# A change to a kernel

A Trainium2 kernel in Tile for eight cores. Each change is traced through the code before it is run; then its result is given, and at the end why.

## The inputs

From the reference program:

~~~python
D_MODEL = 1024
BATCH = 1
SEQ = 512
DEPTH = 2
CHUNK = 64
N_A_LAYERS = DEPTH // 2
N_B_LAYERS = DEPTH - N_A_LAYERS
EPS = 1e-6
RET_HEADS = 4
RET_DK = D_MODEL // RET_HEADS
RET_DV = 2 * RET_DK
RET_QK = RET_HEADS * RET_DK
RET_V = RET_HEADS * RET_DV
RET_IN = 2 * RET_QK + 2 * RET_V
ROPE_BASE = 10000.0
DIFF_HEAD_DIM = 64
DIFF_HEADS = D_MODEL // (2 * DIFF_HEAD_DIM)
DIFF_QK = DIFF_HEADS * 2 * DIFF_HEAD_DIM
DIFF_V = DIFF_HEADS * 2 * DIFF_HEAD_DIM
Q_BLOCK = 128
N_GROUPS = 4
EXPERTS_PER_GROUP = 4
N_EXPERTS = N_GROUPS * EXPERTS_PER_GROUP
TOP_K_IN_GROUP = 2
EXPERT_HIDDEN = D_MODEL
ROUTE_BLOCK = 128
kernel_name = 'yoco_retention_diffattn_hmoe_adaln'
_drawn_inputs = setup_float32
def setup_float32(seed: int = 0) -> dict:
    key = jax.random.key(0)
    ks = jax.random.split(key, 32)
    f32 = jnp.float32
    D = D_MODEL
    def nrm(k, shape, fan_in):
        return jax.random.normal(k, shape, f32) * (fan_in ** -0.5)
    def gain(k, shape):
        return 1.0 + 0.02 * jax.random.normal(k, shape, f32)
    def small(k, shape):
        return 0.01 * jax.random.normal(k, shape, f32)
    return {
        'x': jax.random.normal(ks[0], (BATCH, SEQ, D), f32),
        'c': jax.random.normal(ks[1], (BATCH, D), f32),
        'ada_w': nrm(ks[2], (DEPTH, D, 6 * D), D),
        'ada_b': small(ks[3], (DEPTH, 6 * D)),
        'norm_mix': gain(ks[4], (DEPTH, D)),
        'norm_ffn': gain(ks[5], (DEPTH, D)),
        'ret_w_in': nrm(ks[6], (N_A_LAYERS, D, RET_IN), D),
        'ret_gn': gain(ks[7], (N_A_LAYERS, RET_V)),
        'ret_w_out': nrm(ks[8], (N_A_LAYERS, RET_V, D), RET_V),
        'kv_ada_w': nrm(ks[9], (D, 2 * D), D),
        'kv_ada_b': small(ks[10], (2 * D,)),
        'kv_norm': gain(ks[11], (D,)),
        'kv_w': nrm(ks[12], (D, DIFF_QK + DIFF_V), D),
        'k_norm': gain(ks[13], (DIFF_HEAD_DIM,)),
        'diff_w_q': nrm(ks[14], (N_B_LAYERS, D, DIFF_QK), D),
        'q_norm': gain(ks[15], (N_B_LAYERS, DIFF_HEAD_DIM)),
        'diff_lam': 0.1 * jax.random.normal(ks[16], (N_B_LAYERS, 4, DIFF_HEAD_DIM), f32),
        'diff_subln': gain(ks[17], (N_B_LAYERS, 2 * DIFF_HEAD_DIM)),
        'diff_w_out': nrm(ks[18], (N_B_LAYERS, DIFF_V, D), DIFF_V),
        'moe_w_group': nrm(ks[19], (DEPTH, D, N_GROUPS), D),
        'moe_b_group': small(ks[20], (DEPTH, N_GROUPS)),
        'moe_w_expert': nrm(ks[21], (DEPTH, D, N_EXPERTS), D),
        'moe_b_expert': small(ks[22], (DEPTH, N_EXPERTS)),
        'moe_w1': nrm(ks[23], (DEPTH, N_EXPERTS, D, EXPERT_HIDDEN), D),
        'moe_w3': nrm(ks[24], (DEPTH, N_EXPERTS, D, EXPERT_HIDDEN), D),
        'moe_w2': nrm(ks[25], (DEPTH, N_EXPERTS, EXPERT_HIDDEN, D), EXPERT_HIDDEN),
    }
def setup_float32(seed=0):
    import zlib
    import numpy as np
    out = dict(_drawn_inputs(seed))
    spreads = {}
    factors = {'kv_ada_b': 3.821,
     'kv_norm': 6.432,
     'k_norm': 6.265,
     'q_norm': 8.0,
     'diff_lam': 2.876,
     'diff_subln': 4.726,
     'moe_b_group': 3.62,
     'moe_b_expert': 3.964}
    for name, (base, spread) in spreads.items():
        noise = np.random.default_rng([zlib.crc32(name.encode()), seed]).standard_normal(out[name].shape)
        drawn = base * np.exp(spread * noise) if base else spread * noise
        out[name] = jnp.asarray(drawn.astype(out[name].dtype))
    for name, factor in factors.items():
        out[name] = (out[name] * factor).astype(out[name].dtype)
    return out
def setup_inputs():
    return {k: jnp.asarray(v).astype(jnp.bfloat16) for k, v in setup_float32(0).items()}
~~~

## The kernel

This version passes the check below. Parts that the changes do not touch are left out, as marked.

~~~python
import math
import numpy as np
from concourse import mybir
import concourse.bass as bass
from concourse.kernels.custom_comms import mesh
G = [list(range(8))]
F32 = mybir.dt.float32
F16 = mybir.dt.float16
BF = mybir.dt.bfloat16
ALU = mybir.AluOpType
ACT = mybir.ActivationFunctionType
AX = mybir.AxisListType
EPS = 1e-6
D = 1024
T = 512
LI = 0.8 - 0.6 * math.exp(-0.3)
# ... lines 17 to 31 left out
def kernel(tc, ins, outs):
# ... lines 33 to 38 left out
    blk = np.zeros((128, 128), np.float32)
# ... lines 40 to 51 left out
    pid = nc.sync.partition_id()
    head = (pid >> 1) & 3
    V, S, PE, GP, SY = nc.vector, nc.scalar, nc.tensor, nc.gpsimd, nc.sync
    from contextlib import ExitStack
    es = ExitStack()
    K = es.enter_context(tc.sbuf_pool(name="K", bufs=1))
# ... lines 58 to 62 left out
    SY.dma_start(out=crow[:], in_=ins["c"][0].rearrange("(k p) -> k p", p=128))
    id32 = K.tile([128, 128], F32, name="id32")
    S.dma_start(out=id32[:], in_=id_d[:, :])
    W = {}
    WN = ["w1a", "w3a", "w1b", "w3b", "w2a", "w2b"]
    def wtile(nm, l):
        W[nm] = K.tile([128, 8, D], BF, name=nm + l, tag=nm)
        return W[nm]
    vh = pid & 1
    def wload(nm, l):
        src = ins["moe_" + nm[:2]]
        t = W[nm][:].rearrange("p k f -> p (k f)").rearrange("p (g f) -> p g f", g=2)
        for gg in range(2):
            e = head + 4 * (gg + (2 if nm[2] == "b" else 0))
            for q in range(2):
                if nm[1] == "2":
                    SY.dma_start(out=t[:, gg, 2048 * q:2048 * q + 2048].rearrange("p (k f) -> p k f", k=2),
                                 in_=src[l, bass.ds(e, 1), bass.ds(vh * 512 + 256 * q, 256), :].rearrange("a (k p) f -> p (a k) f", p=128))
                else:
                    SY.dma_start(out=t[:, gg, 2048 * q:2048 * q + 2048].rearrange("p (k f) -> p k f", k=4),
                                 in_=src[l, bass.ds(e, 1), 512 * q:512 * q + 512, bass.ds(vh * 512, 512)].rearrange("a (k p) f -> p (a k) f", p=128))
# ... lines 84 to 89 left out
    E1f = E1[:].rearrange("p k f -> p (k f)")
    wq, wk, wv, wg = (E1f[:, i * 2048:(i + 1) * 2048].rearrange("p (k f) -> p k f", k=8) for i in range(4))
    wB1 = wtile("w3b", "e")
    ada_w, ada_b = ins["ada_w"], ins["ada_b"]
    awv = [ada_w[l].rearrange("(k p) f -> p k f", p=128) for l in range(2)]
    kvav = ins["kv_ada_w"].rearrange("(k p) f -> p k f", p=128)
    SY.dma_start(out=wA, in_=awv[0][:, :, bass.ds(pid * 256, 256)])
    bA = K.tile([2, 128], BF, name="bA")
    SY.dma_start(out=bA[:], in_=ada_b[0:1, bass.ds(pid * 256, 256)].rearrange("a (j p) -> (a j) p", p=128))
    xs = K.tile([128, 4, D], BF, name="xs", tag="hk")
    for c in range(4):
        SY.dma_start(out=xs[:, c, :], in_=ins["x"][0, c * 128:(c + 1) * 128, :])
# ... lines 102 to 107 stand in the diff
    cos, sin, dec = E3[:, 4, :], E3[:, 5, :], E3[:, 6, :]
    id16 = K.tile([128, 128], F16, name="id16")
    V.tensor_copy(id16[:], id32[:])
    one1 = K.tile([1, 128], F32, name="one1")
    V.memset(one1[:], 1.0)
    mh = K.tile([128, 1], F32, name="mh")
    V.memset(mh[:], -0.5)
    epsc = K.tile([128, 1], F32, name="epsc")
    V.memset(epsc[:], EPS)
# ... lines 117 to 120 left out
    SAB = K.tile([128, 240], F16, name="SAB")
    V.memset(SAB[:], 0.0)
    def warm(n, out, rhs):
        for _ in range(n):
            PE.matmul(out, wz[:], rhs, start=True, stop=True)
    onesb = K.tile([128, 128], BF, name="onesb")
    V.memset(onesb[:], 1.0)
    def rsq(t, n):
        V.tensor_scalar(t, t, 1.0 / n, EPS, ALU.mult, ALU.add)
        GP.tensor_tensor(t, t, mh[0:t.shape[0], :].to_broadcast(list(t.shape)), ALU.pow)
    xcur = K.tile([128, T], F32, name="xcur")
    I16 = mybir.dt.int16
    pouti = K.tile([128, 4, 1026], I16, name="pout")
    pout = pouti[:].bitcast(F16)
    def a2a(dst, src):
        mesh.tile_mesh_alltoall_device(tc, dst, src, "R (S p) c f -> S (R p) c f", sizes=dict(c=4, p=16), replica_groups=G)
    def a2a_y(dst, src):
        mesh.tile_mesh_alltoall_device(tc, dst, src, "R (S p) c f -> S (c p) R f", sizes=dict(c=4, p=16), replica_groups=G)
    def ag(dst, src):
        mesh.tile_mesh_allgather_device(tc, dst, src, "R (h p) f -> S (R p) h f", sizes=dict(h=8, p=16), replica_groups=G)
    def ag_w(dst, src):
        mesh.tile_mesh_allgather_device(tc, dst, src, "R (c p) f -> S (R p) c f", sizes=dict(c=4, p=16), replica_groups=G)
    def own_rstd(nm, x, junk, pf):
        ss = K.tile([128, 1], F32, name=nm)
        S.activation(junk, x, ACT.Square, accum_out=ss[:])
        PE.matmul(pf, fold32, ss[:], start=True, stop=True)
        V.tensor_scalar(ss[:], pf, EPS, None, ALU.add)
# ... lines 148 to 176 stand in the diff
        S.copy(hT32[:].rearrange("p k t -> p (k t)"), pt)
        V.scalar_tensor_tensor(hw, xa, ss[:], rows[("sh2", l)][:], ALU.mult, ALU.add)
        hall = K.tile([128, 8, T], F16, name="hall%d" % l, tag="x16")
        ag(hall[:], hw)
        wr32, br32 = RC[l]
        pl = pw_[0:64, 0:20]
        for k in range(8):
            PE.matmul(pl, hT32[:, k % 4, 64 * (k // 4):64 * (k // 4) + 64], wr32[:, k, :], start=(k == 0), stop=(k == 7))
        lg = K.tile([64, 20], F32, name="lg%d" % l)
# ... lines 186 to 191 stand in the diff
    hT = K.tile([128, 8, T], F16, name="hT", tag="hT")
    colA = K.tile([128, 16], F32, name="colA")
    nmT = K.tile([128, 8], F32, name="nmT")
    a1 = K.tile([128, 8], F32, name="a1")
    ada0 = DR.tile([8, 4, 128], F32, name="ada0")
    ada1 = DR.tile([8, 8, 128], F32, name="ada1")
    def ada(AP, wt, bt, nb, tg):
# ... lines 199 to 203 left out
        V.tensor_reduce(ac[:], pa[:], AX.X, ALU.add)
        pr = AP.tile([nb, 128], F32, name="pr", tag=tg)
        PE.transpose(pr[:], ac[:], id32[:])
        rw = (K if nb == 8 else R).tile([nb, 128], F32, name="rw%d" % nb)
        V.tensor_tensor(rw[:], pr[:], bt[:], ALU.add)
        return rw
    with tc.psum_pool(name="AP", bufs=1) as AP:
        ca = R.tile([8, 128], F32, name="ca")
# ... lines 212 to 215 left out
        V.tensor_tensor(cT[:, :, 1], pc[:], cT[:, :, 0], ALU.subtract)
        rA = ada(AP, wA, bA, 2, "pa")
        gA = R.tile([16, 128], F32, name="gA")
        mesh.tile_mesh_allgather_device(tc, gA[:], rA[:], "R j f -> S (R j) f", replica_groups=G)
        nm32 = R.tile([8, 128], F32, name="nm32")
        V.tensor_copy(nm32[:], nmr[:])
        pn = AP.tile([128, 8], F32, name="pn", tag="pc")
        PE.transpose(pn[:], nm32[:], id32[0:8, 0:8])
        V.tensor_copy(nmT[:], pn[:])
        ss = K.tile([128, 4], F32, name="ss")
        for c in range(4):
            jk = R.tile([128, D], F32, name="jk", tag=("sT", "o2")[c % 2])
            if c % 2:
# ... lines 229 to 240 stand in the diff
        pts = []
        for k in range(8):
            if k % 2 == 0:
                pt2 = AP.tile([128, 2, T], F16, name="pt%d" % k)
            for c in range(4):
                PE.transpose(pt2[:, k % 2, c * 128:(c + 1) * 128], x16[:, c, k * 128:(k + 1) * 128], id16[:])
            pts.append(pt2[:, k % 2, :])
        pg = AP.tile([128, 16], F32, name="pg", tag="pc")
        PE.transpose(pg[:], gA[:], id32[0:16, 0:16])
        V.tensor_copy(colA[:], pg[:])
# ... lines 251 to 257 stand in the diff
        pwm = AP.tile([128, T], F32, name="pwm", tag="pa")
        warm(5, pwm[:], hT[:, 0, :])
    rows = {}
    def load_row(l, n, dep=None):
        i = ["g1", "sh2", "sc2", "g2"].index(n)
        if (n, l) in (("g1", 0), ("g2", 0), ("g2", 1)):
            t = K.tile([128, D], F32, name="%s_%d" % (n, l), tag="g")
# ... lines 265 to 288 left out
                                 in_=ada1[r, j:j + n_, :].rearrange("j f -> (j f)").partition_broadcast(64))
                    b += n_
        rows[(n, l)] = t
        if n == "sc2":
            nf = K.tile([128, T], BF, name="nf%d" % l, tag="nf")
            for h in range(2):
# ... lines 295 to 303 stand in the diff
    GP.tensor_copy(wv[0:16, 0, 0:4], gA[:, 0:4])
    GP.tensor_copy(wg[0:16, 0, 0:4], gA[:, 0:4])
    SY.dma_start(out=cos, in_=cos_d[:, :])
    SY.dma_start(out=sin, in_=sin_d[:, :])
    SY.dma_start(out=wv, in_=win[:, :, bass.ds(pid * 256 + 2048, 256)])
    SY.dma_start(out=wB0, in_=awv[0][:, :, bass.ds(pid * 512 + 2048, 512)])
    bB0 = K.tile([4, 128], BF, name="bB0")
    SY.dma_start(out=bB0[:], in_=ada_b[0:1, bass.ds(pid * 512 + 2048, 512)].rearrange("a (j p) -> (a j) p", p=128))
    SY.dma_start(out=wg, in_=win[:, :, bass.ds(pid * 256 + 4096, 256)])
    gnr = K.tile([2, 128], BF, name="gnr")
    SY.dma_start(out=gnr[:], in_=ins["ret_gn"][0:1, bass.ds(pid * 256, 256)].rearrange("a (j p) -> (a j) p", p=128))
    SY.dma_start(out=dec, in_=dec_d[bass.ds(head, 1), :, :].rearrange("a p f -> (a p) f"))
    SY.dma_start(out=wo, in_=ins["ret_w_out"][0, bass.ds(pid * 256, 256), :].rearrange("(j p) f -> p j f", p=128))
    bB1 = K.tile([8, 128], BF, name="bB1")
# ... lines 318 to 328 stand in the diff
            SY.dma_start(out=xo16[64 * h + 16 * c:64 * h + 16 * c + 16, :],
                         in_=ins["x"][0, bass.ds(pid * 16 + c * 128, 16), 512 * h:512 * h + 512])
# ... lines 331 to 336 stand in the diff
            SY.dma_start(out=wr[:, l, :, 4:20], in_=ins["moe_w_expert"][l].rearrange("(k p) f -> p k f", p=128))
# ... lines 338 to 350 stand in the diff
    router_consts()
# ... lines 352 to 362 stand in the diff
        pgn = RP.tile([128, 2], F32, name="pgn", tag="ss")
        PE.transpose(pgn[:], gn32[:], id32[0:2, 0:2])
        gnT = K.tile([128, 2], F32, name="gnT")
        V.tensor_copy(gnT[:], pgn[:])
        qk = {}
        for nm, w in (("q", wq), ("k", wk)):
            ps = []
            for j in range(2):
                p = RP.tile([128, T], F32, name="p%d" % j, tag="p%d" % j)
                for k in range(8):
                    PE.matmul(p[:], w[:, k, j * 128:(j + 1) * 128], hT[:, k, :], start=(k == 0), stop=(k == 7))
                ps.append(p)
            r = R.tile([128, 2, T], F16, name=nm + "r")
            t1, t2, t3, t4 = (E3[:, i, :] for i in range(4))
            V.tensor_tensor(t1, ps[0][:], cos, ALU.mult)
            V.tensor_tensor(t2, ps[1][:], sin, ALU.mult)
            GP.tensor_tensor(r[:, 0, :], t1, t2, ALU.subtract)
            V.tensor_tensor(t3, ps[1][:], cos, ALU.mult)
            V.tensor_tensor(t4, ps[0][:], sin, ALU.mult)
            GP.tensor_tensor(r[:, 1, :], t3, t4, ALU.add)
            qk[nm] = r
        rB0 = ada(RP, wB0, bB0, 4, "ss")
        mesh.tile_mesh_allgather_device(tc, ada0[:], rB0[:], "R j f -> S R j f", replica_groups=G)
        late_early_loads()
        v16 = R.tile([128, 4, 256], F16, name="v16")
# ... lines 388 to 403 left out
        for m in range(4):
            n = T - 128 * m
            p = RP.tile([128, T], F32, name="psc", tag="p2")
            for j in range(2):
                PE.matmul(p[:, 0:n], qk["k"][:, j, m * 128:(m + 1) * 128], qk["q"][:, j, m * 128:T], start=(j == 0), stop=(j == 1))
            V.tensor_tensor(sT[:, m, 0:n], p[:, 0:n], dec[:, 0:n], ALU.mult)
        yT = R.tile([128, 2, T], F16, name="yT", tag="kr")
        o2 = R.tile([128, 2, T], BF, name="o2")
        for j in range(2):
            p = RP.tile([128, T], F32, name="po", tag="p%d" % j)
            for m in range(4):
                PE.matmul(p[:, m * 128:T], v16[:, m, j * 128:(j + 1) * 128], sT[:, m, 0:T - 128 * m], start=(m == 0), stop=(m == 3))
            S.activation(o2[:, j, :], p[:], ACT.Square)
            V.scalar_tensor_tensor(yT[:, j, :], p[:], gnT[:, j:j + 1], gs[:, j, :], ALU.mult, ALU.mult)
        pss = RP.tile([128, 4], F32, name="pss", tag="ss")
# ... lines 419 to 421 left out
        V.tensor_copy(pouti[:, :, 1024:1026].bitcast(F32), pss[:].rearrange("p (c o) -> p c o", o=1))
        for c in range(4):
            for hf in range(2):
                p = RP.tile([128, T], F32, name="pw", tag="p%d" % hf)
                for j in range(2):
                    PE.matmul(p[:], yT[:, j, c * 128:(c + 1) * 128], wog[:, j, hf * 512:(hf + 1) * 512], start=(j == 0), stop=(j == 1))
                if hf == 0:
# ... lines 429 to 455 stand in the diff
        dg = K.tile([128, 4, 240], F16, name="dg")
        GP.memset(dg[:], 0.0)
        for h in range(4):
            V.tensor_scalar(dg[:, h, 112:128], SAB[:, 112:128], s4[:, h:h + 1], None, ALU.mult)
        for hf in range(2):
            for h in range(4):
                PE.matmul(pz[:], dg[:, h, 112 - 64 * hf - 16 * h:240 - 64 * hf - 16 * h], rb[:, h, hf * 512:(hf + 1) * 512], start=False, stop=(hf == 1 and h == 3))
        pf = RP.tile([128, 1], F32, name="pfm", tag="ss")
        pt_ = RP.tile([128, T], F32, name="ptm", tag="p1")
        pl_ = RP.tile([128, 20], F32, name="plm", tag="ss")
        hall0, lg0 = ffn_in(0, pz[:], pf[:], pt_[:], pl_, None, True)
# ... lines 467 to 469 left out
    def after_w0(dep):
        for nm in ("w1b", "w3b", "w2a", "w2b"):
            gate(wtile(nm, "0"), dep)
            wload(nm, 0)
    def mid0(dep):
# ... lines 475 to 477 left out
        mesh.tile_mesh_allgather_device(tc, ada1[:], rc[:], "R j f -> S R j f", replica_groups=G)
        env["L1"] = l1_prep(nc, ins, K, SY, V, S, PE, GP, ada1, id32, pid, blk, dep)
# ... lines 480 to 483 left out
    def after_w1(dep):
        for nm in ("w2a", "w2b"):
            gate(wtile(nm, "1"), dep)
            wload(nm, 1)
    env = dict(locals())
    moe(env, 0)
    wq, wk, wv, mc, qn32, _, mk, on, sub, nlam, l1_post = env["L1"]
    with tc.sbuf_pool(name="T1", bufs=1) as R, tc.psum_pool(name="QP", bufs=2) as RP:
# ... lines 492 to 498 stand in the diff
            if nm == "w2b":
                wo = wtile(nm, "o")
                gate(wo, x16[:, 0, 0:4])
                for q in range(4):
                    SY.dma_start(out=wo[:, 2 * q:2 * q + 2, :], in_=ins["diff_w_out"][0, 256 * q:256 * q + 256, :].rearrange("(k p) f -> p k f", p=128))
                continue
            t = wtile(nm, "1")
            gate(t, x16[:, 0, 0:4])
            wload(nm, 1)
        hT = K.tile([128, 8, T], F16, name="hT1", tag="hT")
        hk = K.tile([128, 8, T], F16, name="hk", tag="hk")
        for k in range(8):
            pt = RP.tile([128, T], F16, name="pt1", tag="p%d" % (k % 2))
            for c in range(4):
                PE.transpose(pt[:, c * 128:(c + 1) * 128], x16[:, (k // 4) * 4 + c, (k % 4) * 128:(k % 4 + 1) * 128], id16[:])
            if k in (1, 5):
                V.tensor_scalar(hk[:, k, :], pt[:], mc[:, 2, k:k + 1], mc[:, 3, k:k + 1], ALU.mult, ALU.add)
# ... lines 516 to 541 stand in the diff
            for k in range(8):
# ... lines 543 to 568 stand in the diff
            aT = R.tile([128, T], F16, name="aT", tag="aT", bufs=2)
            S.copy(aT[:, 0:n], pt[:, 0:n])
            po = RP.tile([128, 128], F32, name="po1", tag="p1")
            for j in range(i + 1):
# ... lines 573 to 594 stand in the diff
        for r in range(8):
            PE.transpose(pt[:, r, :], yb[:, r, :], id16[0:64, 0:64])
        V.tensor_copy(yT[:, :, 64:128], pt[:])
        p = RP.tile([128, T], F32, name="pz1", tag="p1")
# ... lines 599 to 605 stand in the diff
        pt_ = RP.tile([128, T], F32, name="ptm1", tag="p0")
        pl_ = RP.tile([128, 20], F32, name="plm1", tag="p2")
        env["hall1"], env["lg1"] = ffn_in(1, xcur[:], pf[:], pt_[:], pl_, None, False)
        load_row(1, "g2")
    moe(env, 1)
    ob = env["ob"]
    og = K.tile([128, 8, T], BF, name="og", tag="x16")
    ag(og[:], ob[:])
    for h in range(2):
        (SY, S)[h].dma_start(out=outs[0][0, :, h * T:(h + 1) * T].rearrange("(c q) d -> q c d", q=128), in_=og[:, 4 * h:4 * h + 4, :])
    es.close()
def l1_prep(nc, ins, K, SY, V, S, PE, GP, ada1, id32, pid, blk, dep):
    wq = K.tile([128, 8, 128], BF, name="wq1")
    wk = K.tile([128, 8, 128], BF, name="wk1")
    wv = K.tile([128, 8, 128], BF, name="wv1")
    adT = K.tile([32, 128], F32, name="adT")
    nr = K.tile([16, 128], BF, name="nr")
    GP.tensor_copy(nr[:, 0:4], dep[0:16, :])
    SY.dma_start(out=nr[0:8, :], in_=ins["norm_mix"][1].rearrange("(k p) -> k p", p=128))
    SY.dma_start(out=nr[8:16, :], in_=ins["kv_norm"].rearrange("(k p) -> k p", p=128))
    qn = K.tile([128, 2], BF, name="qn")
    GP.tensor_copy(qn[:], dep[:, 0:2])
    for hf in range(2):
        SY.dma_start(out=qn[hf * 64:(hf + 1) * 64, 0:1], in_=ins["q_norm"][0].rearrange("(p o) -> p o", o=1))
        SY.dma_start(out=qn[hf * 64:(hf + 1) * 64, 1:2], in_=ins["k_norm"].rearrange("(p o) -> p o", o=1))
    lamt = K.tile([128, 4, 64], BF, name="lamt")
    GP.tensor_copy(lamt[:, 0, 0:4], dep)
    SY.dma_start(out=lamt[:], in_=ins["diff_lam"][0].partition_broadcast(128))
    sub = K.tile([128, 128], BF, name="sub")
    SY.dma_start(out=sub[:], in_=ins["diff_subln"][0].partition_broadcast(128))
    kvw = ins["kv_w"].rearrange("(k p) f -> p k f", p=128)
    mk = K.tile([1, 128], BF, name="mk")
    GP.memset(mk[:], 0.0)
    GP.memset(mk[:, 0:64], -1e30)
    on = K.tile([1, T], BF, name="on")
    GP.memset(on[:], 0.0)
    GP.memset(on[:, T - 64:T], 1.0)
    if True:
        SY.dma_start(out=adT[0:4, :], in_=ada1[1, 2:6, :])
        SY.dma_start(out=adT[4:8, :], in_=ada1[2, 0:4, :])
        SY.dma_start(out=adT[8:14, :], in_=ada1[0, 0:6, :])
        SY.dma_start(out=adT[14:16, :], in_=ada1[1, 0:2, :])
# ... lines 648 to 650 left out
        SY.dma_start(out=wq[:], in_=ins["diff_w_q"][0].rearrange("(k p) f -> p k f", p=128)[:, :, bass.ds(pid * 128, 128)])
        SY.dma_start(out=wk[:], in_=kvw[:, :, bass.ds(pid * 128, 128)])
        SY.dma_start(out=wv[:], in_=kvw[:, :, bass.ds(pid * 128 + 1024, 128)])
    def post(RP, dep):
        pad = RP.tile([128, 32], F32, name="pad", tag="p0")
# ... lines 656 to 659 left out
        GP.tensor_copy(qn32[:], dep[:, 0:2])
        GP.tensor_copy(lp[:, 0, 0:4], dep)
        V.tensor_copy(nr32[:], nr[:])
        p = RP.tile([128, 16], F32, name="pnr", tag="p1")
# ... lines 664 to 666 left out
        for i in range(2):
            V.scalar_tensor_tensor(mc[:, 2 * i, :], pad[:, 16 * i:16 * i + 8], 1.0, nrc[:, 8 * i:8 * i + 8], ALU.add, ALU.mult)
            V.tensor_copy(mc[:, 2 * i + 1, :], pad[:, 16 * i + 8:16 * i + 16])
        V.tensor_scalar(qn32[:, 0:1], qn[:, 0:1], 0.125, None, ALU.mult)
        V.tensor_copy(qn32[:, 1:2], qn[:, 1:2])
        V.tensor_tensor(lp[:], lamt[:, 0:4:2, :], lamt[:, 1:4:2, :], ALU.mult)
        ls = K.tile([128, 2], F32, name="ls")
        V.tensor_reduce(ls[:], lp[:], AX.X, ALU.add)
# ... lines 675 to 684 stand in the diff
    trib, iot, iop, sel = RC["c"]
    I32 = mybir.dt.int32
    ET = mybir.EngineType
    with tc.sbuf_pool(name="M%d" % l, bufs=1) as M, tc.psum_pool(name="MP%d" % l, bufs=1) as MP:
# ... lines 689 to 694 stand in the diff
        gs = M.tile([64, 1], F32, name="gs")
        S.activation(ge[:], lg[:, 0:4], ACT.Exp, bias=gm[:], accum_out=gs[:])
        mk = M.tile([64, 4], F32, name="mk")
        V.tensor_scalar(mk[:], lg[:, 0:4], gm[:], 0.0, ALU.add, ALU.is_ge)
        V.tensor_scalar(mk[:], mk[:], -1.0, 1e30, ALU.add, ALU.mult)
        em = M.tile([64, 16], F32, name="em")
        V.tensor_tensor(em[:].rearrange("p (g e) -> p g e", e=4), lg[:, 4:20].rearrange("p (g e) -> p g e", e=4),
                        mk[:].unsqueeze(2).to_broadcast([64, 4, 4]), ALU.add)
# ... lines 703 to 705 left out
        V.tensor_tensor(w12[:, 1:2], m8[:, 1:2], m8[:, 0:1], ALU.subtract)
        S.activation(w12[:, 1:2], w12[:, 1:2], ACT.Exp)
        dn = M.tile([64, 1], F32, name="dn")
        V.tensor_scalar(dn[:], w12[:, 1:2], 1.0, gs[:], ALU.add, ALU.mult)
        V.reciprocal(w12[:, 0:1], dn[:])
        V.tensor_tensor(w12[:, 1:2], w12[:, 1:2], w12[:, 0:1], ALU.mult)
        W1 = M.tile([64, 16], F32, name="W1")
        V.tensor_scalar(W1[:], em[:], m8[:, 1:2], w12[:, 1:2], ALU.is_equal, ALU.mult)
        W0 = M.tile([64, 16], F32, name="W0")
        V.tensor_scalar(W0[:], em[:], m8[:, 0:1], w12[:, 0:1], ALU.is_equal, ALU.mult)
        wt = M.tile([64, 16], F16, name="wt")
        V.tensor_tensor(wt[:], W0[:], W1[:], ALU.add)
# ... lines 718 to 728 stand in the diff
        V.tensor_reduce(w4[:], ws[:], AX.X, ALU.add)
        mb = M.tile([128, 4, 4], BF, name="mb")
        V.tensor_scalar(mb[:], w4[:], 0.0, None, ALU.is_gt)
        pos = pm[0][:, 0:16].rearrange("p (c e) -> p c e", e=4)
        cnt = pm[1][:, 0:4]
# ... lines 734 to 737 left out
        PE.matmul(pos, trib[:], mb[:], start=True, stop=False)
        for c in range(3):
            PE.matmul(pos[:, c + 1:4, :], onesb[:], mb[:, c:c + 1, :].to_broadcast([128, 3 - c, 4]), start=False, stop=(c == 2))
        s1 = M.tile([128, 4, 2], F32, name="s1")
        s1b = M.tile([128, 4, 2], F32, name="s1b")
        V.scalar_tensor_tensor(s1[:], pos[:, :, 1:4:2], 1.0, mb[:, :, 1:4:2], ALU.add, ALU.mult)
        V.scalar_tensor_tensor(s1b[:], pos[:, :, 0:4:2], -512.0, mb[:, :, 0:4:2], ALU.add, ALU.mult)
        V.tensor_tensor(s1[:], s1[:], s1b[:], ALU.subtract)
# ... lines 746 to 752 stand in the diff
        Bb = M.tile([128, 4], F32, name="Bb")
        GP.tensor_tensor(nA[:], c4[:, 0:1], c4[:, 1:2], ALU.add)
        GP.tensor_copy(Bb[:, 0:1], c4[:, 0:1])
        GP.tensor_tensor(Bb[:, 2:3], nA[:], c4[:, 2:3], ALU.add)
        GP.tensor_scalar(Bb[:, 1:4:2], Bb[:, 0:4:2], 1.0, None, ALU.add)
        GP.tensor_scalar(ci[:, 4:6], c4[0:1, 0:4:2], -1.0, 512.0, ALU.mult, ALU.add)
        GP.tensor_copy(ci[:, 6:7], nA[0:1, :])
        cs = M.tile([128, 4, 4], F32, name="cs")
        bcB = Bb[:].unsqueeze(1).to_broadcast([128, 4, 4])
        V.tensor_tensor(cs[:, :, 0:4:2], bcB[:, :, 0:4:2], pos[:, :, 0:4:2], ALU.subtract)
        V.tensor_tensor(cs[:, :, 1:4:2], bcB[:, :, 1:4:2], pos[:, :, 1:4:2], ALU.add)
        V.tensor_tensor(cs[:], cs[:], mb[:], ALU.mult)
        s16 = M.tile([128, 2, 4], F16, name="s16")
        with nc.allow_low_precision(reason="one nonzero term; exact in fp16"):
            V.tensor_reduce(s16[:, 0, :], cs[:], AX.X, ALU.add)
            V.tensor_reduce(s16[:, 1, :], w4[:], AX.X, ALU.add)
# ... lines 769 to 773 left out
        def widths(i):
            rgs = vload(ET.PE, i, i + 2, 1)
            for j in (i, i + 1):
                sr = PE.shape_register(j)
                PE.move_shape([sr], [[(1 if j % 2 else -1, rgs[j - i])]])
                srs.append(sr)
        def wv(nm, g):
            t = W[nm + "ab"[g // 2]][:].rearrange("p k f -> p (k f)").rearrange("p (g f) -> p g f", g=2)[:, g % 2, :]
            return t.rearrange("p (k f) -> p k f", f=D if nm == "w2" else 512)
        for i in (0, 2):
            (full,) = vload(ET.Pool, i, i + 1, 1)
            with tc.If(full > 511):
                for n in ("w1", "w3", "w2"):
                    GP.tensor_copy(wv(n, i + 1), wv(n, i))
        def side(ap, g):
            return (ap[..., 0:512] if g % 2 else ap[..., 511::-1]).shape_from_register(srs[g])
        yE = K.tile([128, 2, 8 * T], F16, name="yE%d" % l, tag="rbx")
        yT = yE[:, 0, :].rearrange("p (k t) -> p k t", k=4)
        ysl = yE[:, 1, :].rearrange("p (h s d) -> p h s d", h=2, s=4)
# ... lines 793 to 799 stand in the diff
                p2 = sbp[(4 * sp + k2) % 3]
                for kk in range(2):
                    k = 2 * k2 + kk
                    p = p2[:, kk * T:kk * T + T]
                    for g in (2 * sp, 2 * sp + 1):
                        for c in range(4):
# ... lines 806 to 825 stand in the diff
                p2 = sbp[(2 + st) % 3]
                pa, pb = p2[:, 0:T], p2[:, T:2 * T]
# ... lines 828 to 838 stand in the diff
                if sp == 1:
                    V.scalar_tensor_tensor(PT[:, m, :], pm[0][:], iop[:, m:m + 1], wbc[:], ALU.is_equal, ALU.mult)
        offs = {}
        for nm, E in (("V", ET.DVE), ("S", ET.Activation)):
            offs[nm] = vload(E, 4, 7, 0)
        def down(hf):
            for m in range(4):
                for sp in range(2):
                    p = sbp[(2 * m + sp + 1) % 2]
                    for g in (2 * sp, 2 * sp + 1):
                        w = wv("w2", g)
                        mm = 4 * hf + m
                        o = p[:, 512:1024] if g % 2 else p[:, 511::-1]
                        for k in range(4):
                            PE.matmul(o.shape_from_register(srs[g]), w[:, k, mm * 128:(mm + 1) * 128], side(hid[:, k, sp, :], g), start=(k == 0), stop=(k == 3))
                    of = offs["VS"[m % 2]]
                    dst = yT[:, m, bass.ds(of[2], 512)] if sp else yT[:, m, 0:512]
                    src = p[:, bass.ds(of[sp], 512)]
                    if m % 2:
                        S.copy(dst, src)
                    else:
                        V.tensor_copy(dst, src)
        def tr(hf):
            for st in range(4):
                p = pm[st // 2][:].bitcast(F16).rearrange("p (s f) -> p s f", s=2)
# ... lines 864 to 869 left out
        def comb(hf):
            for c2 in range(2):
                p2 = sbp[2 if hf == 0 else 2 - c2]
# ... lines 873 to 890 left out
        SAB = env["SAB"]
        PE.matmul(p, id32[:], xcur[:], start=True, stop=False)
        for hf, rr in ((0, r0), (1, r1)):
            for q in range(4):
                PE.matmul(p, SAB[:, 112 - 64 * hf - 16 * q:240 - 64 * hf - 16 * q], rr[:, q, :], start=False, stop=(hf == 1 and q == 3))
        if l == 0:
            jk = M.tile([128, T], F32, name="jk1", tag="sa", bufs=2)
            ss = env["own_rstd"]("ss1", p, jk[:], pm[1][:, 0:1])
            xn = M.tile([128, T], F16, name="xn1")
            V.tensor_scalar(xn[:], p, ss[:], None, ALU.mult)
            env["x16b"] = K.tile([128, 8, T], F16, name="x16b", tag="x16")
# ... lines 902 to 909 left out
~~~

## The check

Each version is built for the chip and then run in the instruction-level simulator with its race detector on. The run must end, and the outputs must be finite and agree with the reference within bounds. A version can fail by a data race, a semaphore race, a deadlock, NaN or inf, wrong values, a read of memory that it has not written, or a refusal by the build. The simulator fills memory that was never written with NaN and refuses most reads of bytes that still belong to an earlier tile. Tile gives a tile its slot at its first write; tiles of one tag take their slots in the order in which the code first writes them, while other ready work may be reordered; a deadlock over slots is found when the kernel is built. The race detector takes semaphore waits and drains, with what follows from them, as order. Queue order serves between TensorE's matmuls and transposes, except in the row-tile case below; on another engine it does not order a compute instruction's write after an earlier compute instruction's read, whatever the distance. It also counts as data races, when nothing orders them, two engines on one PSUM bank and 32-partition quadrant, reads included; two matmuls from different row tiles of one tiling mode into one bank and quadrant; and two Pool instructions in which different Q7 cores both read or both write the same 16 partitions, the cores being counted from each operand's start partition. A wait on an engine's compute instruction covers its earlier compute instructions. Most reads of SBUF or PSUM bytes last written under another tensor's name are refused, padding included.

## Change 1, to the kernel above

~~~diff
--- before.py
+++ after.py
@@ -102,6 +102,7 @@
     nmr = K.tile([8, 128], BF, name="nmr")
     S.dma_start(out=nmr[:], in_=ins["norm_mix"][0].rearrange("(k p) -> k p", p=128))
     win = ins["ret_w_in"][0].rearrange("(k p) f -> p k f", p=128)
+    SY.dma_start(out=wq, in_=win[:, :, bass.ds(head * 256, 256)])
     T0cm = tc.sbuf_pool(name="T0", bufs=1)
     R = T0cm.__enter__()
     E3 = K.tile([128, 8, T], F32, name="E3", tag="rbx")
@@ -148,29 +149,30 @@
         GP.tensor_tensor(ss[:], ss[:], mh[:], ALU.pow)
         return ss
     CB = {}
+    env_ = {}
     def router_bias(l, pt, pl, st):
         wr32, br32 = RC[l]
         sh = rows[("sh2", l)]
         for k in range(4):
             PE.transpose(pt[:, k * 128:(k + 1) * 128], sh[:, k * 128:(k + 1) * 128], id32[:])
-        V.tensor_copy(st, pt)
+        S.copy(st, pt)
         for k in range(8):
             o = 128 * (k % 4) + 64 * (k // 4)
             PE.matmul(pl, st[:, o:o + 64], wr32[:, k, :], start=(k == 0), stop=False)
         PE.matmul(pl, one1[:, 0:64], br32, start=False, stop=True)
         CB[l] = K.tile([64, 20], F32, name="cb%d" % l)
-        V.tensor_copy(CB[l][:], pl)
+        S.copy(CB[l][:], pl)
     def ffn_in(l, x, pf, pt, pw_, rhs, copy):
         HB = K.tile([128, 3, T], F16, name="HB%d" % l, tag="hT")
         xa = HB[:, 0:2, :].rearrange("p a f -> p (a f)").bitcast(F32)
         hw = HB[:, 2, :]
         ss = K.tile([128, 1], F32, name="ssm%d" % l)
         jk = K.tile([128, T], F32, name="jkm%d" % l, tag="ac8")
+        S.activation(jk[:], x, ACT.Square, accum_out=ss[:])
         V.tensor_tensor(xa, x, rows[("sc2", l)][:], ALU.mult)
-        S.activation(jk[:], x, ACT.Square, accum_out=ss[:])
+        PE.matmul(pf, fold32, ss[:], start=True, stop=True)
         for k in range(4):
             PE.transpose(pt[:, k * 128:(k + 1) * 128], xa[:, k * 128:(k + 1) * 128], id32[:])
-        PE.matmul(pf, fold32, ss[:], start=True, stop=True)
         V.tensor_scalar(ss[:], pf, EPS, None, ALU.add)
         GP.tensor_tensor(ss[:], ss[:], mh[:], ALU.pow)
         hT32 = K.tile([128, 4, 128], F32, name="hT32%d" % l, tag="sh2x")
@@ -186,6 +188,7 @@
         V.scalar_tensor_tensor(lg[:], pl, ss[0:64, :], CB[l][:], ALU.mult, ALU.add)
         if copy:
             S.copy(xcur[:], x)
+        env_["hw%d" % l] = hw
         return hall, lg
     cT = K.tile([128, 8, 2], F16, name="cT")
     x16 = K.tile([128, 4, D], F16, name="x16", tag="x16")
@@ -229,12 +232,16 @@
                 S.activation(jk[:], xs[:, c, :], ACT.Square, accum_out=ss[:, c:c + 1])
             else:
                 V.tensor_tensor_reduce(jk[:], xs[:, c, :], xs[:, c, :], 1.0, 0.0, ALU.mult, ALU.add, ss[:, c:c + 1])
-        rsq(ss[:], D)
+        rsq(ss[:, 0:3], D)
+        rsq(ss[:, 3:4], D)
         pw0 = AP.tile([128, T], F32, name="pw0", tag="pa")
         for _ in range(8):
             PE.matmul(pw0[:], wz[:].bitcast(BF), xs[:, 3, 0:512], start=True, stop=True)
         for c in range(4):
-            if c == 1:
+            if c == 3:
+                S.activation(x16[:, c, 0:512], xs[:, c, 0:512], ACT.Copy, scale=ss[:, c:c + 1])
+                V.tensor_scalar(x16[:, c, 512:1024], xs[:, c, 512:1024], ss[:, c:c + 1], None, ALU.mult)
+            elif c == 5:
                 S.activation(x16[:, c, :], xs[:, c, :], ACT.Copy, scale=ss[:, c:c + 1])
             else:
                 V.tensor_scalar(x16[:, c, :], xs[:, c, :], ss[:, c:c + 1], None, ALU.mult)
@@ -251,7 +258,7 @@
         V.tensor_scalar(a1[:], colA[:, 8:16], 1.0, None, ALU.add)
         V.tensor_tensor(a1[:], a1[:], nmT[:], ALU.mult)
         for k in range(8):
-            if k % 2:
+            if k in (1, 4, 7):
                 S.activation(hT[:, k, :], pts[k], ACT.Identity, scale=a1[:, k:k + 1], bias=colA[:, k:k + 1])
             else:
                 V.tensor_scalar(hT[:, k, :], pts[k], a1[:, k:k + 1], colA[:, k:k + 1], ALU.mult, ALU.add)
@@ -295,9 +302,7 @@
                 SY.dma_start(out=nf[64 * h:64 * h + 64, :], in_=ins["norm_ffn"][l, 512 * h:512 * h + 512].partition_broadcast(64))
             GP.tensor_tensor(t[:], t[:], nf[:], ALU.mult)
             GP.tensor_tensor(t[:], t[:], nf[:], ALU.add)
-    for i_ in range(2):
-        GP.tensor_copy(E1f[0:16, 2048 * i_:2048 * i_ + 4], gA[:, 0:4])
-    SY.dma_start(out=wq, in_=win[:, :, bass.ds(head * 256, 256)])
+    GP.tensor_copy(wk[0:16, 0, 0:4], gA[:, 0:4])
     SY.dma_start(out=wk, in_=win[:, :, bass.ds(head * 256 + 1024, 256)])
     GP.tensor_copy(E3[0:16, 4, 0:4], gA[:, 0:4])
     GP.tensor_copy(E3[0:16, 5, 0:4], gA[:, 0:4])
@@ -318,11 +323,11 @@
     SY.dma_start(out=bB1[0:6, :], in_=ada_b[1:2, bass.ds(pid * 768, 768)].rearrange("a (j p) -> (a j) p", p=128))
     SY.dma_start(out=bB1[6:8, :], in_=ins["kv_ada_b"][bass.ds(pid * 256, 256)].rearrange("(j p) -> j p", p=128))
     ct = K.tile([128, 780], F32, name="ct")
+    GP.tensor_copy(ct[0:16, 0:4], gA[:, 0:4])
     SY.dma_start(out=ct[:], in_=c_d[:, :])
     fold32, foldr, blk, tri = (ct[:, 128 * i:128 * i + 128] for i in range(4))
     iop = ct[:, 512:516]
     iot = ct[:, 516:772].bitcast(F16)
-    V.tensor_copy(SAB[:, 112:128], ct[:, 772:780].bitcast(F16))
     xo16 = R.tile([128, T], BF, name="xo16")
     for h in range(2):
         for c in range(4):
@@ -331,6 +336,8 @@
     RC = {}
     def router_consts():
         wr = K.tile([128, 2, 8, 20], BF, name="wr")
+        GP.tensor_copy(wr[0:16, 0, 0, 0:4], gA[:, 0:4])
+        GP.tensor_copy(wr[0:16, 1, 0, 0:4], gA[:, 0:4])
         br = K.tile([1, 2, 20], BF, name="br")
         for l in range(2):
             SY.dma_start(out=wr[:, l, :, 0:4], in_=ins["moe_w_group"][l].rearrange("(k p) f -> p k f", p=128))
@@ -338,13 +345,16 @@
         SY.dma_start(out=br[:, :, 0:4], in_=ins["moe_b_group"][:, :].unsqueeze(0))
         SY.dma_start(out=br[:, :, 4:20], in_=ins["moe_b_expert"][:, :].unsqueeze(0))
         wr32 = K.tile([128, 2, 8, 20], F32, name="wr32")
-        GP.tensor_copy(wr32[:], wr[:])
         br32 = K.tile([1, 2, 20], F32, name="br32")
-        GP.tensor_copy(br32[:], br[:])
         for l in range(2):
             RC[l] = (wr32[:, l, :, :], br32[:, l, :])
         trib = K.tile([128, 128], BF, name="trib")
-        GP.tensor_copy(trib[:], tri)
+        def casts():
+            GP.tensor_copy(wr32[:], wr[:])
+            GP.tensor_copy(br32[:], br[:])
+            GP.tensor_copy(trib[:], tri)
+            V.tensor_copy(SAB[:, 112:128], ct[:, 772:780].bitcast(F16))
+        RC["casts"] = casts
         sel = K.tile([128, 4], F16, name="sel")
         SY.dma_start(out=sel[:], in_=sel_d[bass.ds(pid, 1), :, :].rearrange("a p f -> (a p) f"))
         RC["c"] = (trib, iot, iop, sel)
@@ -352,11 +362,11 @@
     def late_early_loads():
         for n in ("g1", "sh2", "sc2"):
             load_row(0, n)
+        SY.dma_start(out=wB1[:, :, 0:768], in_=awv[1][:, :, bass.ds(pid * 768, 768)])
+        SY.dma_start(out=wB1[:, :, 768:1024], in_=kvav[:, :, bass.ds(pid * 256, 256)])
         wtile("w1a", "0")
         gate(W["w1a"], gA[:, 0:4])
         wload("w1a", 0)
-        SY.dma_start(out=wB1[:, :, 0:768], in_=awv[1][:, :, bass.ds(pid * 768, 768)])
-        SY.dma_start(out=wB1[:, :, 768:1024], in_=kvav[:, :, bass.ds(pid * 256, 256)])
     with tc.psum_pool(name="RP", bufs=2) as RP:
         gn32 = R.tile([2, 128], F32, name="gn32")
         V.tensor_copy(gn32[:], gnr[:])
@@ -429,27 +439,29 @@
                     V.tensor_copy(pout[:, c, 0:512], p[:])
                 else:
                     S.copy(pout[:, c, 512:1024], p[:])
+        RC["casts"]()
+        V.tensor_copy(xcur[:], xo16[:])
+        rbi = K.tile([128, 4, 1026], I16, name="rb", tag="rbx")
+        rb = rbi[:].bitcast(F16)
+        a2a(rbi[:], pouti[:])
         rB1 = ada(RP, wB1, bB1, 8, "ss")
-        V.tensor_copy(xcur[:], xo16[:])
         pt_ = RP.tile([128, T], F32, name="ptb", tag="p2")
         pl_ = RP.tile([64, 20], F32, name="plb", tag="ss")
         st_ = R.tile([128, T], F32, name="stb", tag="sT")
         router_bias(0, pt_[:], pl_[:], st_[:])
-        rbi = K.tile([128, 4, 1026], I16, name="rb", tag="rbx")
-        rb = rbi[:].bitcast(F16)
-        a2a(rbi[:], pouti[:])
         for nm in ("w3a",):
             gate(wtile(nm, "0"), rb[:, 0, 0:4])
             wload(nm, 0)
         load_row(0, "g2", rb[:, 0, 0:4])
         pwm = RP.tile([128, T], F32, name="pwm", tag="p2")
-        warm(13, pwm[:], pout[:, 3, 512:1024])
         pz = RP.tile([128, T], F32, name="pz", tag="p0")
         PE.matmul(pz[:], id32[:], xcur[:], start=True, stop=False)
+        warm(5, pwm[:], pout[:, 3, 512:1024])
         sq = K.tile([128, 4], F32, name="sq")
         V.tensor_copy(sq[:].rearrange("p (r o) -> p r o", o=1), rbi[:, :, 1024:1026].bitcast(F32))
         pf = RP.tile([128, 4], F32, name="pf", tag="ss")
         PE.matmul(pf[:], foldr, sq[:], start=True, stop=True)
+        warm(4, pwm[:], rb[:, 3, 0:512])
         s4 = K.tile([128, 4], F32, name="s4")
         V.tensor_scalar(s4[:], pf[:], 1.0 / 512, EPS, ALU.mult, ALU.add)
         GP.tensor_tensor(s4[:], s4[:], mh[:].to_broadcast([128, 4]), ALU.pow)
@@ -492,7 +504,7 @@
         x16, xn = env["x16b"], env["xn"]
         l1_post(RP, xn[:, 0:4])
         pwm = RP.tile([128, T], F32, name="pwm", tag="p3")
-        warm(9, pwm[:], xn[:])
+        warm(7, pwm[:], xn[:])
         for n in ("g1", "sh2", "sc2"):
             load_row(1, n)
         for nm in ("w1a", "w3a", "w2b", "w1b"):
@@ -516,26 +528,27 @@
             else:
                 S.activation(hk[:, k, :], pt[:], ACT.Identity, scale=mc[:, 2, k:k + 1], bias=mc[:, 3, k:k + 1])
             V.tensor_scalar(hT[:, k, :], pt[:], mc[:, 0, k:k + 1], mc[:, 1, k:k + 1], ALU.mult, ALU.add)
+        blkb = K.tile([128, 128], BF, name="blkb")
+        GP.tensor_copy(blkb[:], blk)
         qkT = {}
         pqs, p2s = [], []
-        rq = R.tile([128, 2, T], F32, name="rq")
+        dmy = R.tile([1, 1], F32, name="dmy")
+        S.activation(dmy[:], epsc[0:1, :], ACT.Sqrt)
         for i, (w, h) in enumerate(((wq, hT), (wk, hk))):
             p = RP.tile([128, T], F32, name="pq", tag="p0")
             for k in range(8):
                 PE.matmul(p[:], w[:, k, :], h[:, k, :], start=(k == 0), stop=(k == 7))
-            q2 = R.tile([128, T], F32, name="q2", tag="q2", bufs=2)
+            q2 = R.tile([128, T], BF, name="q2")
             S.activation(q2[:], p[:], ACT.Square)
             p2 = RP.tile([128, T], F32, name="pq2", tag="p1")
-            PE.matmul(p2[:], blk, q2[:], start=True, stop=True)
-            pqs.append(p)
-            p2s.append(p2)
-        for i in range(2):
-            S.activation(rq[:, i, :], p2s[i][:], ACT.Ln, scale=1.0 / 64, bias=epsc[:])
-        S.activation(rq[:], rq[:], ACT.Exp, scale=-0.5)
-        for i, nm in enumerate("qk"):
-            o = R.tile([128, T], F16, name=nm + "T")
-            V.scalar_tensor_tensor(o[:], pqs[i][:], qn32[:, i:i + 1], rq[:, i, :], ALU.mult, ALU.mult)
-            qkT[nm] = o
+            PE.matmul(p2[:], blkb[:], q2[:], start=True, stop=True)
+            rq = R.tile([128, T], F32, name="rq%d" % i)
+            S.activation(rq[:], p2[:], ACT.Sqrt, scale=1.0 / 64, bias=epsc[:])
+            o = R.tile([128, T], F16, name="qk"[i] + "T")
+            V.reciprocal(rq[:], rq[:])
+            V.scalar_tensor_tensor(o[:], p[:], qn32[:, i:i + 1], rq[:], ALU.mult, ALU.mult)
+            qkT["qk"[i]] = o
+        S.activation(dmy[:], epsc[0:1, :], ACT.Exp)
         v16 = R.tile([128, 4, 128], F16, name="v1")
         for c in range(4):
             p = RP.tile([128, 128], F32, name="pv1", tag="p%d" % (2 + c % 2))
@@ -543,26 +556,30 @@
                 PE.matmul(p[:], hk[:, k, c * 128:(c + 1) * 128], wv[:, k, :], start=(k == 0), stop=(k == 7))
             S.copy(v16[:, c, :], p[:])
         y16 = R.tile([128, 4, 128], F16, name="y16")
-        for i in range(4):
+        es_, sms = {}, {}
+        for i in (3, 2, 1, 0):
             n = 128 * (i + 1)
-            es_, iv = [], []
+            sm = R.tile([128, 2], F32, name="sm%d" % i)
             for t in range(2):
                 p = RP.tile([128, T], F32, name="psx", tag="p%d" % (2 + t))
                 pl = slice(64 * t, 64 * t + 64)
                 PE.matmul(p[:, 0:n], qkT["q"][pl, i * 128:(i + 1) * 128], qkT["k"][pl, 0:n], start=True, stop=False)
-                PE.matmul(p[:, 0:n], mk[:], on[:, T - n:T], start=False, stop=True)
+                PE.matmul(p[:, n - 64:n], mk[:], on[:, T - 64:T], start=False, stop=True)
                 mx = R.tile([128, 1], F32, name="mx", tag="mx", bufs=4)
                 V.tensor_reduce(mx[:], p[:, 0:n], AX.X, ALU.max, negate=True)
-                e = R.tile([128, T], F16, name="e", tag="e", bufs=4)
-                sm = R.tile([128, 1], F32, name="sm", tag="sm", bufs=4)
-                S.activation(e[:, 0:n], p[:, 0:n], ACT.Exp, bias=mx[:], accum_out=sm[:])
-                V.reciprocal(sm[:], sm[:])
-                es_.append(e)
-                iv.append(sm)
-            V.tensor_tensor(iv[1][:], iv[1][:], nlam[:], ALU.mult)
-            V.tensor_scalar(es_[1][:, 0:n], es_[1][:, 0:n], iv[1][:], None, ALU.mult)
+                e = R.tile([128, n], F16, name="e%d%d" % (i, t))
+                S.activation(e[:], p[:, 0:n], ACT.Exp, bias=mx[:], accum_out=sm[:, t:t + 1])
+                es_[i, t] = e
+            sms[i] = sm
+        for i in (3, 2, 1, 0):
+            n = 128 * (i + 1)
+            sm = sms[i]
+            iv = R.tile([128, 2], F32, name="iv", tag="iv", bufs=2)
+            V.reciprocal(iv[:], sm[:])
+            rr = R.tile([128, 1], F32, name="rr", tag="rr", bufs=2)
+            V.scalar_tensor_tensor(rr[:], sm[:, 0:1], iv[:, 1:2], nlam[:], ALU.mult, ALU.mult)
             a = R.tile([128, T], F16, name="a", tag="a", bufs=2)
-            V.scalar_tensor_tensor(a[:, 0:n], es_[0][:, 0:n], iv[0][:], es_[1][:, 0:n], ALU.mult, ALU.add)
+            V.scalar_tensor_tensor(a[:, 0:n], es_[i, 1][:], rr[:], es_[i, 0][:], ALU.mult, ALU.add)
             pt = RP.tile([128, T], F16, name="pta", tag="p0")
             for j in range(i + 1):
                 PE.transpose(pt[:, j * 128:(j + 1) * 128], a[:, j * 128:(j + 1) * 128], id16[:])
@@ -573,22 +590,17 @@
                 PE.matmul(po[:], aT[:, j * 128:(j + 1) * 128], v16[:, j, :], start=(j == 0), stop=(j == i))
             so = R.tile([128, 1], F32, name="so", tag="so", bufs=2)
             jo = R.tile([128, 128], F32, name="jo", tag="jo", bufs=2)
-            S.activation(jo[:], po[:], ACT.Square, accum_out=so[:])
+            S.activation(jo[:], po[:], ACT.Square, scale=iv[:, 0:1], accum_out=so[:])
             V.tensor_scalar(so[:], so[:], 1.0 / 128, EPS, ALU.mult, ALU.add)
             GP.tensor_tensor(so[:], so[:], mh[:], ALU.pow)
-            V.tensor_scalar(so[:], so[:], 1.0 - LI, None, ALU.mult)
+            V.tensor_tensor(so[:], so[:], iv[:, 0:1], ALU.mult)
             V.scalar_tensor_tensor(y16[:, i, :], po[:], so[:], sub[:], ALU.mult, ALU.mult)
         yb = K.tile([64, 8, 128], F16, name="yb", tag="rbx")
         a2a_y(yb[:], y16[:])
         gate(wtile("w3b", "1"), yb[:, 0, 0:4])
         wload("w3b", 1)
         pwm = RP.tile([128, T], F32, name="pwm", tag="p3")
-        pt_ = RP.tile([128, T], F32, name="ptb1", tag="p0")
-        pl_ = RP.tile([64, 20], F32, name="plb1", tag="p2")
-        st_ = R.tile([128, T], F32, name="stb1", tag="q2", bufs=2)
-        router_bias(1, pt_[:], pl_[:], st_[:])
-        warm(2, pwm[:], aT[:])
-        warm(3, pwm[:], y16[:].rearrange("p c f -> p (c f)"))
+        warm(8, pwm[:], aT[:])
         yT = R.tile([128, 8, 192], F16, name="yT1")
         GP.memset(yT[:], 0.0)
         pt = RP.tile([128, 8, 64], F16, name="pty", tag="p0")
@@ -599,7 +611,11 @@
         for hf in range(2):
             for r in range(8):
                 PE.matmul(p[:], yT[:, r, 64 - 64 * hf:192 - 64 * hf], wo[:, r, hf * 512:(hf + 1) * 512], start=(hf == 0 and r == 0), stop=(hf == 1 and r == 7))
-        t1 = R.tile([128, T], F32, name="tz1", tag="q2", bufs=2)
+        pt_ = RP.tile([128, T], F32, name="ptb1", tag="p0")
+        pl_ = RP.tile([64, 20], F32, name="plb1", tag="p2")
+        st_ = R.tile([128, T], F32, name="stb1", tag="rq0")
+        router_bias(1, pt_[:], pl_[:], st_[:])
+        t1 = R.tile([128, T], F32, name="tz1", tag="rq1")
         V.tensor_tensor(t1[:], p[:], rows[("g1", 1)][:], ALU.mult)
         V.tensor_tensor(xcur[:], xcur[:], t1[:], ALU.add)
         pf = RP.tile([128, 1], F32, name="pfm1", tag="p2")
@@ -675,10 +691,12 @@
         S.activation(ls[:], ls[:], ACT.Exp)
         V.tensor_tensor(nlam[:], ls[:, 1:2], ls[:, 0:1], ALU.subtract)
         V.tensor_scalar(nlam[:], nlam[:], -LI, None, ALU.add)
+        GP.tensor_scalar(subs[:], sub[:], 1.0 - LI, None, ALU.mult)
     mc = K.tile([128, 4, 8], F32, name="mc")
     qn32 = K.tile([128, 2], F32, name="qn32")
+    subs = K.tile([128, 128], F32, name="subs")
     nlam = K.tile([128, 1], F32, name="nlam")
-    return wq, wk, wv, mc, qn32, blk, mk, on, sub, nlam, post
+    return wq, wk, wv, mc, qn32, blk, mk, on, subs, nlam, post
 def moe(env, l):
     (tc, nc, ins, K, W, rows, RC, xcur, id32, id16, onesb, one1, rsq, ag, a2a, pout, V, S, PE, GP, SY) = (
         env[n] for n in "tc nc ins K W rows RC xcur id32 id16 onesb one1 rsq ag a2a pout V S PE GP SY".split())
@@ -689,6 +707,12 @@
         pm = [MP.tile([128, T], F32, name="pm%d" % i) for i in range(2)]
         hall, lg = env["hall%d" % l], env["lg%d" % l]
         env["after_h%d" % l](hall[:, 0, 0:4])
+        sbp = [MP.tile([128, 2 * T], F32, name="sb%d" % i) for i in range(3)]
+        hw = env["env_"]["hw%d" % l]
+        for i in range(6):
+            env["warm"](2 if i < 3 else 1, sbp[i % 3][:, 0:T], hw)
+            if i < 3:
+                env["warm"](1, sbp[i][:, T:2 * T], hw)
         gm = M.tile([64, 1], F32, name="gm")
         V.tensor_reduce(gm[:], lg[:, 0:4], AX.X, ALU.max, negate=True)
         ge = M.tile([64, 4], F32, name="ge")
@@ -718,11 +742,6 @@
         wall = M.tile([128, 4, 16], F16, name="wall")
         env["ag_w"](wall[:], wt[:])
         env["after_w%d" % l](wall[:, 0, 0:4])
-        sbp = [MP.tile([128, 2 * T], F32, name="sb%d" % i) for i in range(3)]
-        for i in range(5):
-            env["warm"](2 if i < 3 else 1, sbp[i % 3][:, 0:T], hall[:, 0, 0:T])
-            if i < 3:
-                env["warm"](1, sbp[i][:, T:2 * T], hall[:, 0, 0:T])
         ws = M.tile([128, 4, 4, 4], F16, name="ws")
         V.tensor_tensor(ws[:], wall[:].rearrange("p c (g e) -> p c g e", e=4), sel[:].unsqueeze(1).unsqueeze(1).to_broadcast([128, 4, 4, 4]), ALU.mult)
         w4 = M.tile([128, 4, 4], F32, name="w4")
@@ -746,7 +765,7 @@
         P = M.tile([128, 4, 2, T], BF, name="P", tag="P")
         for sp in range(2):
             for c in range(4):
-                V.tensor_scalar(P[:, c, sp, :], iot, s1[:, c, sp:sp + 1], None, ALU.is_equal)
+                (GP if sp and c > 1 else V).tensor_scalar(P[:, c, sp, :], iot, s1[:, c, sp:sp + 1], None, ALU.is_equal)
         c4 = M.tile([128, 4], F32, name="c4")
         V.tensor_copy(c4[:], cnt)
         nA = M.tile([128, 1], F32, name="nA")
@@ -793,7 +812,6 @@
         xA = K.tile([128, 8, T], BF, name="xT%d" % l, tag="hk")
         xB = env["pouti"][:].rearrange("p c f -> p (c f)")[:, 0:4096].bitcast(BF).rearrange("p (k t) -> p k t", k=8)
         xT = [xA[:], xB]
-        xlo = [yE[:, i, :].bitcast(BF).rearrange("p (k t) -> p k t", k=8) for i in range(2)]
         for sp in range(2):
             widths(2 * sp)
             for k2 in range(4):
@@ -806,20 +824,15 @@
                             PE.matmul(side(p, g), hall[:, (k // 4) * 4 + c, (k % 4) * 128:(k % 4 + 1) * 128], side(P[:, c, sp, :], g), start=(c == 0), stop=(c == 3))
                 dst = xT[sp][:, 2 * k2:2 * k2 + 2, :]
                 src = p2[:].rearrange("p (k t) -> p k t", k=2)
-                if k2 % 2 or l == 0:
+                if k2 % 2:
+                    V.tensor_copy(dst, src)
+                else:
                     S.copy(dst, src)
-                else:
-                    V.tensor_copy(dst, src)
-                if l == 0:
-                    V.tensor_tensor(xlo[sp][:, 2 * k2:2 * k2 + 2, :], src, dst, ALU.subtract)
         env["mid%d" % l](xA[:, 7, 0:4])
-        for i in range(2):
-            for c in range(4):
-                PE.matmul(pm[i][:, c * 128:(c + 1) * 128], s16[:, i, c:c + 1].to_broadcast([128, 128]), id16[:], start=True, stop=True)
+        env["mid%d" % l](xA[:, 7, 0:4])
         hid = K.tile([128, 4, 2, T], BF, name="hid%d" % l, tag="hT")
         PT = M.tile([128, 4, T], F16, name="PT")
         wbc = M.tile([128, T], F32, name="wbc", tag="hw")
-        S.copy(wbc[:], pm[1][:])
         for sp in range(2):
             for m in range(4):
                 st = sp * 4 + m
@@ -828,11 +841,13 @@
                 for wn, p in (("w1", pa), ("w3", pb)):
                     for g in (2 * sp, 2 * sp + 1):
                         w = wv(wn, g)
-                        xs = [xT[sp], xlo[sp]] if l == 0 else [xT[sp]]
                         for k in range(8):
-                            for xi, xx in enumerate(xs):
-                                PE.matmul(side(p, g), w[:, k, m * 128:(m + 1) * 128], side(xx[:, k, :], g),
-                                          start=(k == 0 and xi == 0), stop=(k == 7 and xi == len(xs) - 1))
+                            PE.matmul(side(p, g), w[:, k, m * 128:(m + 1) * 128], side(xT[sp][:, k, :], g), start=(k == 0), stop=(k == 7))
+                if st == 3:
+                    for i in range(2):
+                        for c in range(4):
+                            PE.matmul(pm[i][:, c * 128:(c + 1) * 128], s16[:, i, c:c + 1].to_broadcast([128, 128]), id16[:], start=True, stop=True)
+                    S.copy(wbc[:], pm[1][:])
                 sa = M.tile([128, T], F32, name="sa", tag="sa", bufs=2)
                 S.activation(sa[:], pa, ACT.Silu)
                 V.tensor_tensor(hid[:, m, sp, :], sa[:], pb, ALU.mult)
~~~

### Trace

1. Hunks, in order.
 - `wq` load moves up, before pool T0; its gate goes, and `wk` gets its own.
 - `router_bias` copies move to ScalarE. In `ffn_in` Square goes first and the `pf` matmul goes before the transposes. `env_` keeps `hw`.
 - `rsq(ss)` splits 0:3 / 3:4, `x16` chunk 3 splits between S and V, and `hT` takes S for k in (1,4,7).
 - `ct` and `wr` get gates. The casts and the `SAB` copy move into `RC["casts"]`. The `wB1` load goes ahead of `w1a`.
 - The A2A is issued earlier; warm counts change.
 - Layer 1: Ln/Exp becomes Sqrt plus reciprocal, `blkb`/`q2` become BF. Attention runs i = 3,2,1,0 in two loops, with per-i `e` tiles, ratio `rr` and scaled `subs`. `warm(8, pwm[:], aT[:])` replaces two warms. `router_bias(1)` moves after the output matmuls.
 - `moe`: `sbp` and warms move up, reading `hw`; part of `P` goes to GP; `xlo` is gone; `mid` is called twice; the `pm` broadcast moves to st==3.

2. `SY.dma_start(out=wq, in_=win[...])`: does anything hold E1 then? `wq` is columns 0:2048 of `E1f`, and the removed gate wrote only E1's first columns. The definition of E1 is in left-out lines, but its views were already formed above. Tile orders the load before the q matmuls as a RAW. No fault shows.

3. Casts: are `wr32`, `br32` and `trib` written before they are read? `RC["casts"]()` runs right after the `pout` loop. `router_bias(0,...)` reads `wr32` after that, `dg` reads `SAB` after that, and `trib` is read in `moe`. `SAB` outside 112:128 comes from the memset. Written before read in each case.

4. `ffn_in` order: Square fills `ss`, then `PE.matmul(pf, fold32, ss[:])`, then the transposes of `xa`. S and V both read the bank of `x`, and Tile's bank tracking serializes them.

5. Layer 1 normalisation: rq = sqrt(p2/64 + eps), `V.reciprocal(rq[:], rq[:])`, then the product with `p` and `qn32`. That equals the old power -0.5. `q2` in BF with `blkb` in BF is a matching pair, and `blkb` is written by GP from `blk`, a slice of `ct`. The rounding is averaged over 64 squares, a small error.

6. Attention algebra: old a = e0/s0 + nlam·e1/s1. New a = e0 + e1·(s0/s1)·nlam, which is s0 times the old. `Square` takes `scale=iv[:, 0:1]`, so the mean is that of the old output, and `so` is then multiplied by iv0. The factor 1-LI sits in `subs`, written in `post`. Values agree. The mask now covers `p[:, n-64:n]` only; `on` was 0 elsewhere, so the sum is unchanged.

7. Do the score tiles survive the split? First trip i=3: e30, e31 are [128,512]; middle i=1: [128,256]; last i=0: [128,128]. Each has its own name and is written whole by Exp before the second loop reads it. `sm3`..`sm0` likewise get both columns through `accum_out`.

8. Now `aT`, tag "aT", bufs=2, shape [128,512]. Write: `S.copy(aT[:, 0:n], pt[:, 0:n])`.
 - i=3: n=512, all columns written.
 - i=2: n=384, second slot, columns 0:384.
 - i=1: n=256, in a freed slot.
 - i=0: n=128, columns 0:128 only.
 Inside the loop, `aT[:, j * 128:(j + 1) * 128]` with j ≤ i reads only written columns.

9. After the loop: `warm(8, pwm[:], aT[:])`. Which tile does `aT` name? The one of the last trip, which is now i=0. `warm` does `PE.matmul(out, wz[:], rhs, ...)` with rhs of 512 columns. Columns 128:512 of that tile have no writer. Could another line write them? The only printed write to `aT` is the copy of 0:n, and the tag's next tile would carry another name. In whichever of the two slots it lies, those 384 columns × 2 bytes = 768 bytes per partition hold an earlier trip's `aT` (i=3, 2 or 1) or were never written. Under the ascending order the last tile had n=512 and the same read was whole; the reversal removed that cover. The read is not conditional, and `pwm` being scratch does not excuse the access. This is a refused read on every schedule.

10. Remaining places. `router_bias(1)`: `st_` has tag "rq0", whose last reader is the q product; `t1` follows in "rq1". Nothing overlaps by order of use.

11. `moe` warms: `hw` is `HB[:, 2, :]`, all 512 columns written by `scalar_tensor_tensor` before `ag`. `hid` shares tag "hT" and is first written later, so the slot is held until these reads end. PSUM: `pm` 2 banks and `sbp` 3×2 banks, 8 in all.

12. `env["mid%d" % l]` runs twice. The second `l1_prep` asks the same bufs=1 names again; the first set's written tiles have only finished writes and no later reader, since `env["L1"]` is overwritten and `post` closes over the second set. `ada1` is rewritten with the same rows, ordered by Tile. The printed lines show waste; parts of `mid0` and all of `mid1` are left out.

13. `pm` at st==3: `PT` first reads `pm[0]` and `wbc` at sp=1, st=4, after they are filled. `pos` and `cnt` are consumed earlier. Dropping `xlo` leaves bf16 inputs in layer 0, where `hid` was bf16 already; the loss is of that order, and no bound is printed to weigh it against.

14. Ranking: the `aT[:]` read after the reversed loop is certain and sits in layer 1, after layer 0's `moe`. Precision in layer 0 is only a possibility and would show at the end. The forecast is a refused read of bytes that the last `aT` tile never wrote.

Verdict before the run: it reads memory that it has not written, or goes out of bounds (chance of passing: 4 in 100).

### Result

The version read memory that it had not written, or went out of bounds.

~~~text
concourse.bass_interp.WorkerFailure: Worker process crashed during simulation: 1 (exit code 1), 2 (exit code 1), 3 (exit code 1), 4 (exit code 1), 5 (exit code 1), 6 (exit code 1), 7 (exit code 1), 8 (exit code 1)
Worker 1 raised RuntimeError: Attempt to read data for sbuf tensor aT_2111 (id: 223) accessed memory that's potentially conflicting with
- sa_1475 (line 851, id: 151)
- aT_2069 (line 586, id: 211)
(The other workers' errors are in this exception's `raised`, and on stderr.)
~~~

## Trying a fix

Step 9 found this: `aT_2111` is the i=0 tile, written only in columns 0:128. Its slot likely last served i=2, which accounts for `aT_2069` in columns 128:384 and leaves 384:512 to `sa_1475`. The warm's `aT[:]` names 512 columns; `y16` has that many written at that point.

~~~diff
--- before.py
+++ after.py
@@ -601,5 +601,5 @@
         wload("w3b", 1)
         pwm = RP.tile([128, T], F32, name="pwm", tag="p3")
-        warm(8, pwm[:], aT[:])
+        warm(8, pwm[:], y16[:].rearrange("p c f -> p (c f)"))
         yT = R.tile([128, 8, 192], F16, name="yT1")
         GP.memset(yT[:], 0.0)
~~~

All four trips write their 128 columns of `y16`, so the eight warm matmuls read 512 written fp16 columns; the version before the change made the same read beside `a2a_y`. No tile or space is added. What remains is what the stop hid: the twice-called `mid1`, the moved `router_bias(1)`, and the values after layer 0 lost `xlo`, where a shifted router choice is the main risk. Chance of passing: 77 in 100.

The patched version passed the check.

The run confirms that the refused read is gone and that layer 0 without `xlo`, the doubled `mid` call and the moved `router_bias(1)` pass together; no hunk was tested alone, and nothing was run on a chip. The patch cures the fault: all 512 columns read are written. It gives up the earlier start, since the warms now wait for the last `y16` write. `es_[3, 0][:]`, also 512 written columns, was another operand to use.

## Why change 1 failed

The rule is the check's own: most reads of SBUF or PSUM bytes last written under another tensor's name are refused, and this matmul's read of `aT[:]` is one of them. It goes by the bytes that the access names, whatever becomes of the product.

In the kernel before the change the loop ran upward and its last n was 512, so `warm(2, pwm[:], aT[:])` read a fully written tile.

On a chip the stale columns would only feed `pwm`, which no printed line reads, so only the checker objects. Not run on a chip.

The trace in hindsight. The forecast was right, and step 9 decided it by the true cause.

Step 9 is false in its list of what the 384 columns hold: "an earlier trip's `aT` (i=3, 2 or 1) or were never written". The message also names `sa_1475`, a tile of another tag.

Step 12's view of the doubled `mid` call rested in part on left-out lines. The patched version keeps both calls and passes, so under the check they do no harm. Step 13's precision doubt is settled too: the patched version also lacks `xlo` and agrees within the bounds.

Step 2 rested in part on the unseen definition of E1, and its "only E1's first columns" is too narrow: the removed loop also wrote columns 2048:2052, which the new `wk` gate now writes. Step 4's bank of `x` exists in layer 0 only; in layer 1 `ffn_in` is given `xcur[:]`, an SBUF tile.

To carry over. When a loop over tiles of varying width is reversed or reordered, check every use after the loop of a name bound inside it: it now means the last trip's tile, which may be written only in part.
